# A change to a kernel

A Trainium2 kernel in raw Bass. Each change is traced through the code before it is run; then its result is given, and at the end why.

## The inputs

From the reference program:

~~~python
D_MODEL = 1024
BATCH = 1
SEQ = 512
DEPTH = 1
DEC_BATCH = 8
DEC_SEQ = 8
PAST_LEN = 4096
PAGE_SIZE = 128
HEAD_DIM = 64
N_HEADS_A = 8
WIDTH_A = N_HEADS_A * HEAD_DIM
MOBA_BLOCK = 256
MOBA_TOPK = 3
Q_CHUNK = 128
N_HEADS_B = 8
WIDTH_B = N_HEADS_B * HEAD_DIM
D_DECAY_LORA = 64
D_AAA_LORA = 64
D_GATE_LORA = 128
RWKV_PROJ = 3 * WIDTH_B + D_DECAY_LORA + D_AAA_LORA + D_GATE_LORA
PROJ_W = 3 * WIDTH_A + RWKV_PROJ + 2 * D_MODEL
D_FF = 2816
CONV_W = 3
RMS_EPS = 1e-6
GN_EPS = 64e-5
SPLIT_IN = (WIDTH_A, 2 * WIDTH_A, 3 * WIDTH_A, 3 * WIDTH_A + RWKV_PROJ)
SPLIT_B = (WIDTH_B, 2 * WIDTH_B, 3 * WIDTH_B, 3 * WIDTH_B + D_DECAY_LORA, 3 * WIDTH_B + D_DECAY_LORA + D_AAA_LORA)
kernel_name = 'hybrid_moba_rwkv7_convffn_step'
~~~

The reference program's inputs, by name, type and shape:

~~~text
x_prompt: float32 [1, 512, 1024]
x_sample: float32 [8, 8, 1024]
cache_k: float32 [1, 320, 128, 8, 64]
cache_v: float32 [1, 320, 128, 8, 64]
page_table: int32 [8, 32]
state_wkv: float32 [1, 8, 8, 64, 64]
state_tshift: float32 [1, 8, 1792]
state_conv: float32 [1, 8, 2, 5632]
ln1_g: float32 [1, 1024]
w_in: float32 [1, 1024, 5376]
w_br_a: float32 [1, 512, 1024]
mu: float32 [1, 1792]
w0: float32 [1, 512]
w2: float32 [1, 64, 512]
a0: float32 [1, 512]
a2: float32 [1, 64, 512]
g2: float32 [1, 128, 512]
k_k: float32 [1, 512]
k_a: float32 [1, 512]
r_k: float32 [1, 8, 64]
lnx_g: float32 [1, 512]
lnx_b: float32 [1, 512]
w_br_b: float32 [1, 512, 1024]
w_o: float32 [1, 1024, 1024]
ln2_g: float32 [1, 1024]
w_up: float32 [1, 1024, 5632]
conv_w: float32 [1, 3, 5632]
conv_b: float32 [1, 5632]
w_down: float32 [1, 2816, 1024]
lnf_g: float32 [1024]
~~~

## The kernel

This version passes the check below. Parts that the changes do not touch are left out, as marked.

~~~python
from contextlib import ExitStack
import numpy as np
import concourse.bass as bass
from concourse import mybir
F32 = mybir.dt.float32
F32R = mybir.dt.float32r
I32 = mybir.dt.int32
ALU = mybir.AluOpType
ACT = mybir.ActivationFunctionType
AX = mybir.AxisListType
P = 128
D = 1024
KT = D // P
SEQ = 512
DB, DT = 8, 8
NS = DB * DT
T = SEQ + NS
HALF = T // 2
HD = 64
HP = 4
WA = 512
NPB = 1792 // P
NG = D // P
# ... lines 24 to 30 left out
PAIRS = DB // 2
PER = NBLK + 1
STEPS = PAIRS * PER
# ... lines 34 to 37 left out
SAMPLE_POS = 7
CHUNK_STAGES = 17
# ... lines 40 to 44 left out
C = 64
NCH = SEQ // C
# ... lines 47 to 56 left out
W_GATE = 26
W_OUT = W_GATE + 3 * NG
# ... lines 59 to 68 left out
CV = {}
# ... lines 70 to 91 left out
    same = (s // DT) == (t // DT)
# ... lines 93 to 120 left out
class Line:
    def __init__(self, eng, sem, base=0):
        self.eng, self.sem, self.base, self.n = eng, sem, base, 0
    def did(self, ins):
        ins.then_inc(self.sem, 1)
        self.n += 1
        return ins
    def settle(self):
        self.eng.wait_ge(self.sem, self.base + self.n)
# ... lines 130 to 160 left out
def layout():
# ... lines 162 to 164 left out
    for i in range(STEPS):
        for part in range(4):
            now += ((5, 2)[i % PER == 0], 0, (12, 4)[i % PER == 0] + (12, 3)[(i + 1) % PER == 0], 0)[part]
            for _ in range(1 + part % 2):
                k = a // 3 % 4 + 1
                if part % 2 and a < 3 * UNITS and (i, part) not in unit_at and unit_free <= now + 5 and 48 * a <= 3 * UNITS * (i + 1):
# ... lines 171 to 175 left out
                    unit_at[i, part] = a
# ... lines 177 to 179 left out
                elif n < STAGES and (i, part) not in chunk_at and chunk_free <= now + (5 if last_unit is None else 8) and now + weight_of(n)[0] / 2 <= 40 + 16.5 * (4 * i + part + 1):
                    if n >= SAMPLE_POS * CHUNK_STAGES + 8 and (last_unit is None or i < last_unit + 4):
# ... lines 182 to 185 left out
                    chunk_at[i, part] = n
                    n += 1
    assert n == STAGES and a == 3 * UNITS, (n, a)
    return chunk_at, unit_at
CHUNK_AT, UNIT_AT = layout()
LAST_UNIT = max(i for i, part in UNIT_AT)
SAMPLE_END = max(i for (i, part), n in CHUNK_AT.items() if n < SAMPLE_POS * CHUNK_STAGES + SAMPLE_STAGES)
# ... lines 193 to 210 stand in the diff
          yT, kT_out, v_out, vs_out, wkvp, tsh_out, conv_out, wkvs):
    ctx = ExitStack()
    with ctx:
        with nc.sbuf_tensor("below_ptab", [P, ARENA], F32), nc.sbuf_tensor("ptab", [1, DB * NPG], I32) as ptab:
            pass
        placed = [0]
        def view(at, *shape, dtype=F32):
            placed[0] += 1
            n = int(np.prod(shape))
            assert at + n <= ARENA and at % ALIGN == 0, (at, n)
            with ExitStack() as scope:
                if at:
                    scope.enter_context(nc.sbuf_tensor(f"before{placed[0]}", [P, at], F32))
                v = scope.enter_context(nc.sbuf_tensor(f"buffer{placed[0]}_at{at}", [P, n], dtype))[:, :]
            if len(shape) == 2:
                return v.rearrange("p (a b) -> p a b", a=shape[0])
            if len(shape) == 3:
                return v.rearrange("p (a b c) -> p a b c", a=shape[0], b=shape[1])
            return v
        def split_view(at, *shape):
            return view(at, *shape, dtype=F32R)
        xh, xl = split_view(37760, KT, T), split_view(4608, KT, T)
        xh1 = split_view(17920, KT, T)
# ... lines 234 to 239 stand in the diff
        wlg = [split_view(27392 + 1024 * i, KT, P) for i in range(4)]
        oah, oal = split_view(4608, HP, T), split_view(13312, HP, T)
        ybh, ybl = split_view(6912, HP, T), split_view(15616, HP, T)
        mh, ml = split_view(22528, KT, T), split_view(17920, KT, T)
        wuh = [split_view(13312 + 1024 * i, KT, P) for i in range(2)]
        hhl = split_view(18176, NF, T)
        WD_AT = (15360, 9216, 10624, 12032)
        wdh = [split_view(a, KH, P) for a in (16768, 37760, 39168, 40576)]
        wdl = [split_view(a, KH, P) for a in WD_AT]
        ps = ctx.enter_context(nc.psum_tensor("ps", [P, 8, 512], F32))
# ... lines 250 to 259 left out
        yb = view(15616, HP, T)
        ub = [view(13312 + 600 * i, 600) for i in range(2)]
        df = view(13312 + 1200, 600)
# ... lines 263 to 269 stand in the diff
        vp = view(2304, 4, WA)
        vsm = view(42368, WA)
        rw = view(25088, 20, T)
        R, K, V, AL, BE = (rw[:, 4 * i:4 * i + 4, :] for i in range(5))
        wad = view(36608, T)
        gd = view(36608 + T, T)
        aa = view(37760, 2, HP, C)
        mm1 = view(38272, 2, HP, C)
        mkv = view(38784, 2, HP, C)
        bk = view(39296, 2, HP, C)
        tt = view(39808, 2, HP, C)
        amt = view(40320, LEVELS - 1, HP, C)
        xx = view(41600, HP, C)
        ww = view(41856, HP, C)
        uu = view(42112, HP, C)
# ... lines 285 to 287 left out
        at = [BASE]
# ... lines 289 to 299 left out
        w2a2, g2 = lo[:, 0:WA], lo[:, WA:2 * WA]
# ... lines 301 to 335 left out
        ident, ones, bones, causal = (cst[:, CV[n]:CV[n] + P] for n in ("ident", "ones", "bones", "causal"))
        geps = cst[:, CV["geps"]:CV["geps"] + 1]
        spread = cst[:, CV["spread"]:CV["spread"] + P]
# ... lines 339 to 350 left out
        def mpair(name, at=0):
            a = CV[name] + at
            return cst[:, a:a + 128].rearrange("p (a o b) -> p a o b", a=2, o=1).to_broadcast([P, 2, HP, C])
        def mone(name, at=0):
            a = CV[name] + at
            return cst[:, a:a + 64].rearrange("p (o b) -> p o b", o=1).to_broadcast([P, HP, C])
        def pcol(name, i):
            if isinstance(i, int):
                return pv[:, PV[name] + i:PV[name] + i + 1]
            return pv[:, bass.ds(i + PV[name], 1)]
# ... lines 361 to 366 left out
        def pair(b):
            return ps[:, 2 * b:2 * b + 2, 0:HALF]
        def lin(a):
            return a.rearrange("p (h n) -> p h n", h=2)
        def lin3(a):
            return a.rearrange("p o (h n) -> p (o h) n", h=2)
        def q4(bank, j=0):
            return ps[:, bank, 256 * j:256 * j + 256].rearrange("p (a b) -> p a b", a=HP)
        def q8(bank):
            return ps[:, bank, :].rearrange("p (c a b) -> p c a b", c=2, a=HP)
        def two_banks():
# ... lines 378 to 383 stand in the diff
            for hp in range(HP):
                for half in range(2):
                    yield hp, slice(64 * half, 64 * half + 64)
# ... lines 387 to 389 left out
        w_a, w_g, w_u, w_d = sems("w_in", 4), sems("w_gate", 3), sems("w_up", 4), sems("w_down", 4)
        w_hi, w_lo, xh_ready, xs_even, xs_odd, hh_hi, hh_lo, yb_split, oa_split, st_stored = (sem(n) for n in (
# ... lines 392 to 403 left out
        ch_g, ch_ev, ch_amt, ch_x, ch_xe, ch_d, ch_te, ch_w, ch_we, ch_u, ch_ue, ch_y, ch_ye, ch_s, st_ready = (sem(n) for n in (
            "c_gram", "c_gram_out", "c_levels", "c_x", "c_x_out", "c_d", "c_t", "c_w", "c_w_out", "c_u", "c_u_out",
            "c_y", "c_y_out", "c_s", "state_ready"))
        ss_ex, ss_w, ss_we, ss_u, ss_ue, ss_y, ss_s, ss_st = (sem(n) for n in (
            "ss_exp", "ss_w", "ss_w_out", "ss_u", "ss_u_out", "ss_y", "ss_s", "ss_state"))
        sa_q, sa_lg, sa_lo, sa_gs, sa_ex, sa_tp, sa_tc, sa_pv, sa_oe, sa_m, sa_w, sa_ob, sa_ot, sa_oo = (sem(n) for n in (
            "s_q", "s_logits", "s_lowest", "s_gate_sum", "s_exp", "s_transposed", "s_pt", "s_pv", "s_o_out", "s_least", "s_weights",
            "s_o", "s_ot", "s_oa"))
        gn_mm, gn_dev, gn_sq, gn_rt, gn_nm, gn_aff, gn_out, yb_hi = (sem(n) for n in (
            "gn_mm", "gn_deviation", "gn_sq", "gn_rt", "gn_normed", "gn_affine", "gn_out", "yb_hi"))
        ga_mm, m_done, ga_sig, gn_rc = sem("gate_mm"), sem("m_done"), sem("gate_sigmoid"), sem("gn_inverse")
        ga_free = sems("gate_free", 4)
        o_mm, h_done = sem("o_mm"), sem("h_done")
# ... lines 417 to 424 left out
        def _(e):
            def w_tile(n):
# ... lines 427 to 430 left out
                e.dma_start(wr[n % 4], w_in[IN_ORDER[n]]).then_inc(w_a[n % 4], 16)
# ... lines 432 to 466 left out
            for f in range(FILLS):
# ... lines 468 to 472 left out
                elif f == STATES_OUT:
                    e.wait_ge(ss_st, HP)
# ... lines 475 to 478 left out
                elif f == GATES_IN:
                    e.wait_ge(st_ready, NCH + 1)
                    e.dma_start(wkvp, st[:, :, :].rearrange("p a b -> p (a b)")).then_inc(st_stored, 16)
                    for s in range(2):
                        e.dma_start(wrg[s], w_in[26 + 8 * s]).then_inc(w_g[s], 16)
                    e.dma_start(wrg[2], w_br[0]).then_inc(w_g[2], 16)
                fill(f)
# ... lines 486 to 499 stand in the diff
                elif i >= 4:
                    e.wait_ge(o_mm, i - 3)
                e.dma_start(wrg[(i + 3) % 4], w_o[i]).then_inc(w_a[(i + 3) % 4], 16)
            def up_tiles(it):
                for s in range(4):
                    if it == 0:
                        e.wait_ge(o_mm, (1, 6, 6, 1)[s])
                    else:
                        e.wait_ge(up_mm, it * 4 + (s - 3))
                    e.dma_start(wr[s], tile_of(w_up, it * 2 + (s // 2 + NF * (s % 2)))).then_inc(w_u[s], 16)
            up_tiles(0)
            e.wait_ge(o_mm, KT)
# ... lines 512 to 527 left out
            e.wait_ge(st_stored, 16)
            e.wait_ge(stored, 16 * N_STORES)
        @block.tensor
        def _(e):
# ... lines 532 to 537 left out
            def halves_of(b):
                return [(ps[:, 2 * b + h, 0:HALF], slice(h * HALF, (h + 1) * HALF)) for h in range(2)]
            def padded_of(b):
                return [(ps[:, 2 * b, 0:256], slice(0, 256)), (ps[:, 2 * b + 1, 0:320], slice(256, T))]
            def project(outs, w, act, nk, done, k0=0, start=True, stop=True, a0=0, act_ready=None):
                for k in range(nk):
                    if act_ready is not None:
                        act_ready(a0 + k)
                    i = split_product(outs, (w[0][:, k0 + k, :], w[1][:, k0 + k, :]), (row_of(act[0], a0 + k), row_of(act[1], a0 + k)),
                                      start and k == 0, stop and k == nk - 1)
                i.then_inc(done, 1)
# ... lines 549 to 675 left out
            def gram(n, k):
# ... lines 677 to 680 left out
                if k == 0 and n:
                    e.wait_ge(ch_ye, n - (n > SAMPLE_POS))
                if k == 2:
                    e.wait_ge(st_ready, n + 1 - (n > SAMPLE_POS))
                if k == 0 and n == SAMPLE_POS + 1:
                    e.wait_ge(ss_st, HP)
# ... lines 687 to 711 left out
            def chunk_w(c):
                e.wait_ge(st_ready, c + 1)
                sA = AL[:, :, cols_of(c)]
                for a in range(2):
                    cols = slice(a * C, (a + 1) * C)
# ... lines 717 to 729 left out
            def chunk_y(c):
# ... lines 731 to 739 left out
                for a in range(2):
                    cols = slice(a * C, (a + 1) * C)
# ... lines 742 to 757 left out
            def sample_w(hp):
                if hp == 0:
                    e.wait_ge(s_s0, 16)
                cols = slice(hp * C, (hp + 1) * C)
# ... lines 762 to 774 left out
            def sample_y(hp):
                e.wait_ge(ss_ue, 1)
                cols = slice(hp * C, (hp + 1) * C)
# ... lines 778 to 786 left out
            def sample_s(hp):
                exu, exv = (ex[2], ex[3]) if hp % 2 == 0 else (ex[0], ex[1])
                e.wait_ge(ss_ex, 2 * HP + hp + 1)
                if hp >= 2:
                    e.wait_ge(ss_st, hp - 1)
# ... lines 792 to 859 left out
            def out_turn(p):
                e.wait_ge(sa_ob, p + 1)
                e.wait_ge(sa_oe, min(STEPS, PER * (p + 1) + 12))
                e.transpose(ps[:, 6, 0:P], acc[0], ident).then_inc(sa_ot, 1)
            def chunk_stage(n):
# ... lines 865 to 869 left out
                elif k < 4:
                    gram(number(c), k)
                elif k < 14:
# ... lines 873 to 917 stand in the diff
                if k0 == 0:
                    e.wait_ge(w_lo, W_GATE + gate_tile(c, s) + 1)
# ... lines 920 to 926 stand in the diff
                    i = split_product(halves_of(s), (wh[s][:, k, :], wlg[s][:, k, :]), (xh[:, k, :], xlg[:, k, :]), k == 0, k == KT - 1)
                if k1 == KT:
                    i.then_inc(ga_mm, 1)
            qk_step(0)
            for i in range(STEPS):
                if i:
                    turn_step(i)
                chunk_stage(CHUNK_AT.get((i, 0)))
                end_work(i, 0)
                attention(UNIT_AT.get((i, 1)))
                chunk_stage(CHUNK_AT.get((i, 1)))
# ... lines 938 to 940 left out
                if i + 1 < STEPS:
                    qk_step(i + 1)
                chunk_stage(CHUNK_AT.get((i, 2)))
# ... lines 944 to 947 left out
                chunk_stage(CHUNK_AT.get((i, 3)))
            def branches(c):
                e.wait_ge(w_lo, W_GATE + gate_tile(c, 2) + 1)
                for s, act in ((3, (ybh, ybl)), (2, (oah, oal))):
                    if c:
                        e.wait_ge(ga_free[s], c)
                    else:
# ... lines 955 to 961 stand in the diff
                    if c == 0:
                        out_turn(PAIRS - 1)
                    gate_part(c + 1, 1, 0, KT)
                branches(c)
            for i in range(KT):
                e.wait_ge(w_lo, W_OUT + i + 1)
                if i == 0:
                    e.wait_ge(ga_free[0], NG)
                elif i < 3:
                    e.wait_ge(ga_free[i], NG)
                else:
                    e.wait_ge(h_done, i - 2)
                project(halves_of(i % 3), (wh[i % 3], wlg[(i + 3) % 4]), (mh, ml), KT, o_mm,
                        act_ready=(lambda k: e.wait_ge(m_done, k + 1)) if i == 0 else None)
            for q in range(2 * NF):
                s = q % 4
                e.wait_ge(w_lo, W_UP + q + 1)
                if q < 3:
                    e.wait_ge(h_done, (7, 8, 6)[q])
# ... lines 981 to 984 left out
                project(padded_of(s), (wuh[s % 2], wl[s]), xs, KT, up_mm, act_ready=xn_split(2) if q == 0 else None)
                if q == 0:
                    e.wait_ge(ga_free[3], NG)
                    square_sums(1)
            for i, (c, h) in enumerate(HALVES):
# ... lines 990 to 995 left out
                project(halves_of(c % 3), (wdh[i % 4], wdl[i % 4]), (hhh, hhl), KH, dn_mm, start=(h == 0), stop=(h == 1),
# ... lines 997 to 1000 left out
        def _(e):
            def square_part(n, k):
                if k >= 3:
                    e.wait_ge(sq_sum, 6 * n + k - 2)
                e.activation(sqs[n][k % 2] if k else sqa[n], (x if n else x0)[:, k, :], ACT.Square).then_inc(sq_ready, 1)
            def root(n):
                e.wait_ge(ms_ready, n + 1)
                e.activation(rs, rs, ACT.Sqrt).then_inc(rt_ready, 1)
            def w_split(hi, raw, arrived, n):
                e.wait_ge(arrived, n)
                e.activation(hi[:, :, :], raw, ACT.Copy).then_inc(w_hi, 1)
# ... lines 1012 to 1017 left out
            for k in range(KT):
                e.wait_ge(s_x[k // 2], 16)
                e.activation(xh1[:, k, :], x0[:, k, :], ACT.Copy, scale=pcol("ln1", k)).then_inc(xh_ready, 1)
# ... lines 1021 to 1029 left out
            def lora_out(hp):
                for w, (dst, name) in enumerate(((AL, "w0"), (BE, "a0"))):
                    e.wait_ge(pr_w, 2 * hp + w + 1)
                    e.activation(lin(dst[:, hp, :]), pair(2 + w), ACT.Sigmoid, bias=pcol(name, hp)).then_inc(pr_sig, 1)
            def decays(hp):
# ... lines 1035 to 1038 left out
                e.activation(f, BE[:, hp, :], ACT.Identity, bias=omka[:, hp:hp + 1], scale=pcol("ka", hp)).then_inc(pr_exp, 1)
# ... lines 1040 to 1043 left out
                e.activation(total, total, ACT.Exp, scale=EM05).then_inc(pr_exp, 1)
            for m_ in range(NR + NQ):
# ... lines 1046 to 1051 left out
                elif 2 <= m_ < 6:
                    e.wait_ge(xm_done, m_)
                    e.activation(tmp[m_ - 2], K[:, m_ - 2, :], ACT.Square, scale=pcol("kk", m_ - 2)).then_inc(pr_sq, 1)
# ... lines 1055 to 1058 left out
                elif m_ == 7:
                    e.wait_ge(pr_mx, 1)
                    e.activation(knr, knr, ACT.Sqrt).then_inc(pr_rt, 1)
# ... lines 1062 to 1095 left out
            def weights(p):
                e.wait_ge(sa_m, p + 1)
                e.activation(wt, bm, ACT.Exp, bias=sc[:, 0:1], scale=-1.0).then_inc(sa_w, 1)
            def pt_out(i):
# ... lines 1100 to 1102 left out
                if i % PER == 0:
                    for s in range(2):
                        mine = slice(16 * s, 16 * s + 16)
# ... lines 1106 to 1111 left out
            def chunk_copies(n):
# ... lines 1113 to 1117 left out
                    e.activation(xx[:, :, :], q4(0), ACT.Copy).then_inc(ch_xe, 1)
                elif c is not None and k == 14:
                    e.wait_ge(ch_w, c + 1)
                    e.activation(by_bank(ww), two_banks(), ACT.Copy).then_inc(ch_we, 1)
# ... lines 1122 to 1142 stand in the diff
                    for k in range(2 * (i - LAST_CHUNK) - 2, 2 * (i - LAST_CHUNK)):
                        e.activation(xh[:, k, :], x[:, k, :], ACT.Copy, scale=pcol("ln1", k)).then_inc(xh_ready, 1)
# ... lines 1145 to 1159 stand in the diff
            exp_step(0)
            for i in range(STEPS):
                pt_out(i)
                attention(UNIT_AT.get((i - 1, 3)))
                chunk_copies(CHUNK_AT.get((i, 0)))
                end_work(i, 0)
                chunk_copies(CHUNK_AT.get((i, 1)))
                attention(UNIT_AT.get((i, 1)))
                o_out(i)
                if i + 1 < STEPS:
                    exp_step(i + 1)
                chunk_copies(CHUNK_AT.get((i, 2)))
                end_work(i, 2)
                chunk_copies(CHUNK_AT.get((i, 3)))
                if i > PER and i % PER == 2:
                    weights(i // PER - 1)
            weights(PAIRS - 1)
            def gate_sigmoid(c, s):
                e.wait_ge(ga_free[s], c + 1)
                e.activation(gt[c % 2][s], gt[c % 2][s], ACT.Sigmoid).then_inc(ga_sig, 1)
            for c in range(NG):
                for s in range(2):
# ... lines 1182 to 1189 stand in the diff
                square_part(1, c)
            for i in range(KT):
                if i < 3:
                    e.wait_ge(ga_mm, gate_products(NG - 1, i))
                else:
                    e.wait_ge(o_mm, i - 2)
                w_split(wh[i % 3], wrg[(i + 3) % 4], w_a[(i + 3) % 4], 16 * (i // 4 + 1 + (7, 7, 6, 6)[(i + 3) % 4]))
                if i >= 3:
                    h_out(i - 3)
            w_split(wuh[0], wr[0], w_u[0], 16)
            h_out(KT - 3)
            h_out(KT - 2)
            w_split(wuh[1], wr[1], w_u[1], 16)
# ... lines 1203 to 1207 left out
            for q in range(2 * NF):
# ... lines 1209 to 1214 left out
                e.activation(cc[s], cu[s][:, 2:594], ACT.Identity, bias=pcol("cb", col), scale=pcol("cw2", col)).then_inc(up_c0, 1)
# ... lines 1216 to 1236 left out
        def _(e):
            def w_split(n, lo, raw, hi):
                e.wait_ge(w_hi, n + 1)
                e.tensor_tensor(lo[:, :, :], raw, hi[:, :, :], ALU.subtract).then_inc(w_lo, 1)
# ... lines 1241 to 1245 left out
            def square_sum(n, k):
# ... lines 1247 to 1249 left out
                e.tensor_tensor(sqa[n], sqa[n], sqs[n][k % 2], ALU.add).then_inc(sq_sum, 1)
# ... lines 1251 to 1253 left out
            def decayed(hp):
# ... lines 1255 to 1259 left out
                e.tensor_tensor(R[:, hp, :], R[:, hp, :], up_to, ALU.mult).then_inc(pr_r, 1)
# ... lines 1261 to 1279 left out
                for l in range(LEVELS - 1):
                    i = e.tensor_tensor(amt[:, l, :, :], aa[:, 1, :, :], mone("lvl", 128 + 64 * l), ALU.mult)
                i.then_inc(ch_amt, 1)
# ... lines 1283 to 1290 stand in the diff
                    square_sum(1, i - 3)
            w_split(W_UP, wl[0], wr[0], wuh[0])
            square_sum(1, KT - 3)
            square_sum(1, KT - 2)
            w_split(W_UP + 1, wl[1], wr[1], wuh[1])
            e.wait_ge(o_mm, KT)
# ... lines 1297 to 1321 left out
        def _(e):
# ... lines 1323 to 1350 left out
            for k in range(1, KT - 1):
# ... lines 1352 to 1354 left out
                e.tensor_tensor(sqa[0], sqa[0], sqs[0][k % 2], ALU.add).then_inc(sq_sum, 1)
# ... lines 1356 to 1361 left out
            for j in range(2):
                cols = slice(256 * j, 256 * j + 256)
                for t4 in range(5):
                    bank = ((0, 1, 2, 3, 4), (6, 7, 0, 1, 2))[j][t4]
                    e.wait_ge(v_tile, 5 * j + t4 + 1)
                    if t4 < 4:
                        e.tensor_scalar(vp[:, t4, cols], ps[:, bank, 0:256], rsc[:, t4:t4 + 1], None, ALU.mult).then_inc(v_evac, 1)
                    else:
# ... lines 1370 to 1372 left out
                        e.tensor_copy(vsm[0:NS, cols], d).then_inc(v_evac, 1)
            SH = 2
            e.wait_ge(s_c1, 64)
            def shift(m_, dst):
# ... lines 1377 to 1387 left out
                e.scalar_tensor_tensor(out=dst[:, SEQ:T].rearrange("p (b n) -> p b n", b=DB),
                                       in0=df[:, 513:585].rearrange("p (b n) -> p b n", b=DB)[:, :, 0:8], scalar=mu,
                                       in1=u[:, 514:586].rearrange("p (b n) -> p b n", b=DB)[:, :, 0:8],
                                       op0=ALU.mult, op1=ALU.add).then_inc(xm_done, 1)
# ... lines 1392 to 1435 left out
            for m_ in range(NR + NQ):
# ... lines 1437 to 1440 left out
                else:
# ... lines 1442 to 1448 left out
                    else:
                        e.tensor_tensor(lin(kf[:, c - HP, :]), pair(m_ % 2), lin(rs), ALU.mult).then_inc(qk_out, 1)
                if m_ == 6:
                    e.wait_ge(pr_ss, 1)
                    e.tensor_scalar(lin(knr), pair(2), 1e-24, None, ALU.max).then_inc(pr_mx, 1)
                elif m_ == 8:
                    e.wait_ge(pr_rt, 1)
                    e.reciprocal(knr, knr).then_inc(pr_rc, 1)
# ... lines 1457 to 1480 left out
            e.sem_inc(st_ready, 1)
            e.sem_inc(pr_done, 1)
            def gram_out(n, k):
                masks = ("ms0", "ms1") if n == SAMPLE_POS else ("mp0", "mp1")
                e.wait_ge(ch_g, n * 4 + (k + 1))
                if k == 0:
# ... lines 1487 to 1493 left out
                    e.tensor_tensor(tt[:, :, :, :], tt[:, :, :, :], mpair("eye2"), ALU.add).then_inc(ch_te, 1)
# ... lines 1495 to 1501 left out
            def d_out(c, l):
                e.wait_ge(ch_d, products(c) + (l + 1))
                e.tensor_tensor(tt[:, :, :, :], tt[:, :, :, :], q8(2), ALU.add).then_inc(ch_te, 1)
# ... lines 1505 to 1509 left out
            def new_state(hp):
# ... lines 1511 to 1514 left out
                e.tensor_tensor(s0[:, hp, :, :], s0[:, hp, :, :],
                                lc[:, hp, 8:16].rearrange("p (b o) -> p b o", o=1).to_broadcast([P, DB, C]), ALU.mult).then_inc(ss_st, 1)
# ... lines 1517 to 1563 left out
            def low_step(i):
                p, j = i // PER, i % PER
                e.wait_ge(sa_lg, i + 1)
                if j == 0:
                    d = ps[:, 7, 0:NS]
                    e.tensor_tensor(d, d, cst[:, CV["newm"] + p * NS:CV["newm"] + (p + 1) * NS], ALU.add).then_inc(sa_gs, 1)
# ... lines 1570 to 1573 left out
            def gate_step(i):
                p, j = i // PER, i % PER
                if j:
                    e.wait_ge(sa_ex, i + 1)
                    e.tensor_reduce(gsum[p % 2][:, j - 1:j], ps[:, 7, 0:BLK], AX.X, ALU.add).then_inc(sa_gs, 1)
# ... lines 1579 to 1609 left out
            def combine(p, blocks):
# ... lines 1611 to 1621 left out
                if blocks[-1] == PER - 1:
                    e.wait_ge(own["acc"], (p + 1) * PER)
                    e.tensor_tensor(acc[0], acc[0], acc[1], ALU.add).then_inc(sa_ob, 1)
            def o_rows(p):
                e.wait_ge(sa_ot, p + 1)
# ... lines 1627 to 1633 left out
            def chunk_out(n):
# ... lines 1635 to 1644 left out
                elif k == 16:
                    e.wait_ge(ch_y, c + 1)
                    e.tensor_copy(by_bank(R[:, :, cols_of(c)]), two_banks()).then_inc(ch_ye, 1)
# ... lines 1648 to 1650 left out
                    e.tensor_tensor(st[:, :, :], st[:, :, :], lc[:, :, c:c + 1].to_broadcast([P, HP, C]), ALU.mult).then_inc(st_ready, 1)
# ... lines 1652 to 1659 left out
            def att_norm(u):
# ... lines 1661 to 1663 left out
                la.did(e.reciprocal(rin[:, j:j + 2], rsm[:, j:j + 2]))
                la.settle()
# ... lines 1666 to 1676 left out
                    att_max(a // 3)
                elif a % 3 == 2:
                    att_out(a // 3)
            def att_second(a):
# ... lines 1681 to 1717 stand in the diff
                    e.wait_ge(oa_hi, 1)
                    e.tensor_tensor(oal[:, :, 0:SEQ], oa[:, :, 0:SEQ], oah[:, :, 0:SEQ], ALU.subtract).then_inc(oa_split, 1)
                if (i, part) == (STEPS - 1, 0):
                    for hp in range(HP):
                        e.wait_ge(yb_hi, hp + 1)
                        e.tensor_tensor(ybl[:, hp, :], yb[:, hp, :], ybh[:, hp, :], ALU.subtract).then_inc(yb_split, 1)
                if (i, part) == (STEPS - 1, 2):
                    e.wait_ge(sa_pv, STEPS - 1)
                    gate_out(0, 0)
            def gate_out(c, s):
                e.wait_ge(ga_mm, gate_products(c, s))
                e.tensor_tensor(lin(gt[c % 2][s]), pair(s), lin(rs), ALU.mult).then_inc(ga_free[s], 1)
            low_step(0)
            for i in range(STEPS):
                p, j = i // PER - 1, i % PER
                att_second(UNIT_AT.get((i - 1, 3)))
                chunk_out(CHUNK_AT.get((i, 0)))
# ... lines 1735 to 1764 left out
            e.wait_ge(sa_oo, PAIRS + 1)
# ... lines 1766 to 1768 left out
            for c in range(NG):
# ... lines 1770 to 1773 left out
                for s, g in ((3, g1), (2, g0)):
                    e.wait_ge(ga_sig, 2 * c + s - 1)
                    e.wait_ge(ga_mm, gate_products(c, s))
                    e.tensor_tensor(lin(g), lin(g), pair(s), ALU.mult).then_inc(ga_free[s], 1)
# ... lines 1778 to 1784 left out
                e.tensor_tensor(ml[:, c, :], m[:, c, :], mh[:, c, :], ALU.subtract).then_inc(m_done, 1)
# ... lines 1786 to 1789 left out
            for c in range(KT):
                e.wait_ge(o_mm, c + 1)
                e.tensor_tensor(lin(x[:, c, :]), lin(x[:, c, :]), pair(c % 3), ALU.add).then_inc(h_done, 1)
# ... lines 1793 to 1807 left out
            def taps(q):
# ... lines 1809 to 1815 left out
                e.scalar_tensor_tensor(out=cc[s], in0=cu[s][:, 0:592], scalar=pcol("cw0", col), in1=cc[s],
                                       op0=ALU.mult, op1=ALU.add).then_inc(up_cv, 1)
# ... lines 1818 to 1837 left out
            for c in range(KT):
                e.wait_ge(dn_mm, finished[c])
                e.tensor_tensor(lin(x[:, c, :]), lin(x[:, c, :]), pair(c % 3), ALU.add).then_inc(y_done, 1)
# ... lines 1841 to 1849 left out
    def tiles(w, nk, cols=None):
# ... lines 1851 to 1869 left out
        "w_in": tiles(a["w_in"][0], KT),
        "w_br": np.concatenate([tiles(a["w_br_a"][0], HP), tiles(a["w_br_b"][0], HP)], axis=2),
        "w_o": tiles(a["w_o"][0], KT),
# ... lines 1873 to 1899 left out
~~~

## The check

Each version is built for the chip and then run in the instruction-level simulator with its race detector on. The run must end, and the outputs must be finite and agree with the reference within bounds. A version can fail by a data race, a semaphore race, a deadlock, NaN or inf, wrong values, a read of memory that it has not written, or a refusal by the build. The simulator fills memory that was never written with NaN and refuses most reads of bytes that still belong to an earlier tile.

## Change 1, to the kernel above

~~~diff
--- before.py
+++ after.py
@@ -193,18 +193,19 @@
 LAST_CHUNK = max(i for i, part in CHUNK_AT)
 def fill_behind(i):
     return next(f for f in range(FILLS) if fill_step(f) - RING >= i)
-GN_AT = {(LAST_CHUNK + 1 + k // 2, 2 * (k % 2)): k for k in range(9)}
+EARLY_T = (NCH - 1) * C
+LATE_T = T - EARLY_T
+EARLY_AT = {(max(i for (i, part), n in CHUNK_AT.items() if n < SAMPLE_POS * CHUNK_STAGES) + 1 + k, 2): k for k in range(10)}
+LATE_AT = {(LAST_CHUNK + 1 + k // 2, 2 * (k % 2)): k for k in range(7)}
 STATES_IN, STATES_OUT, X_IN, GATES_IN = (fill_behind(i + 1) for i in (LAST_UNIT, SAMPLE_END, SAMPLE_END + 1, LAST_CHUNK))
-GATE_AT = {(STEPS - 3, 0): (0, 0, 1), (STEPS - 3, 2): (0, 1, 4), (STEPS - 2, 0): (0, 4, 5), (STEPS - 2, 2): (0, 5, 8), (STEPS - 1, 0): (1, 0, 1),
-           (STEPS - 1, 2): (1, 1, 8)}
+GATE_AT = {(STEPS - 4, 2): (0, 0, 3), (STEPS - 3, 0): (0, 3, 4), (STEPS - 3, 2): (0, 4, 7), (STEPS - 2, 0): (0, 7, 8), (STEPS - 2, 2): (1, 0, 3),
+           (STEPS - 1, 0): (1, 3, 4), (STEPS - 1, 2): (1, 4, 8)}
 def gate_products(c, s):
     if s < 2:
         return 4 * c - 1 + s if c else 1 + s
     return 4 * c + (8 - s if c + 1 < NG else 6 - s)
 def gate_tile(c, s):
-    if s < 2:
-        return (s, 3 + s)[c] if c < 2 else 3 * c - 1 + s
-    return min(3 * c + 4, 3 * NG - 1) if c else 2
+    return 3 * c + s
 def unit_of(u):
     return u // 4, u % 4
 def build(nc, xin, kvcache, pages, s0t, sshift, sconv, pvec, consts, lora, w_in, w_br, w_o, w_up, w_down,
@@ -234,6 +235,9 @@
         wh1 = [split_view(22528 + 1024 * i, KT, P) for i in range(2)]
         wl = [split_view(9216 + 1024 * i, KT, P) for i in range(4)]
         wh = [split_view(a, KT, P) for i, a in enumerate((42368, 43392, 10368))]
+        wbh = [wh[2], split_view(36608, KT, P)]
+        wbl = [split_view(a, KT, P) for a in (29440, 30464)]
+        wrb = [view(a, KT, P) for a in (29440, 30464)]
         wvh = [view(25088 + 2048 * i, 2, KT, P, dtype=F32R) for i in range(2)]
         wvl = [view(9216 + 2048 * i, 2, KT, P, dtype=F32R) for i in range(2)]
         xlg = split_view(32000, KT, T)
@@ -263,7 +267,7 @@
         qf, kf = view(13312, HP, T), view(0, HP, T)
         tmp = [view(37760 + T * i, T) for i in range(8)]
         knr = view(43392, T)
-        dsq = [view(34304 + T * i, T) for i in range(4)]
+        dsq = view(34304, HP, T)
         wrg = [view(27392 + 1024 * i, KT, P) for i in range(4)]
         s0 = view(0, HP, DB, 64)
         ex = [view(2048 + 512 * i, DB, 64) for i in range(4)]
@@ -378,6 +382,8 @@
             return ps[:, 0:2, 0:2 * C].rearrange("p b (a n) -> p b a n", a=2)
         def by_bank(a):
             return a.rearrange("p (a b) n -> p b a n", b=2)
+        def late(bank):
+            return ps[:, bank, 0:HP * LATE_T].rearrange("p (a n) -> p a n", a=HP)
         def cols_of(c):
             return slice(SEQ, T) if c is None else slice(c * C, (c + 1) * C)
         def heads():
@@ -486,14 +492,13 @@
                 if f == 2:
                     e.wait_ge(qk_out, 2 * HP)
                     e.dma_start(kT_out, kf[:, :, :]).then_inc(k_stored, 16)
-            for c in range(1, NG + 1):
-                if c < NG:
-                    for s in range(2):
-                        e.wait_ge(ga_mm, gate_products(c - 1, s))
-                        e.dma_start(wrg[s], w_in[c + (26 + 8 * s)]).then_inc(w_g[s], 16)
+            for c in range(1, NG):
+                for s in range(2):
+                    e.wait_ge(ga_mm, gate_products(c - 1, s))
+                    e.dma_start(wrg[s], w_in[c + (26 + 8 * s)]).then_inc(w_g[s], 16)
                 if c > 1:
                     e.wait_ge(ga_mm, gate_products(c - 2, 2))
-                    e.dma_start(wrg[2], w_br[c - 1]).then_inc(w_g[2], 16)
+                e.dma_start(wrb[c % 2], w_br[c]).then_inc(w_g[2], 16)
             for i in range(KT):
                 if i in (1, 2, 3):
                     e.wait_ge(ga_mm, gate_products(NG - 1, i - 1))
@@ -873,45 +878,65 @@
                     (level_x, level_d)[k % 2](c, (k - 4) // 2)
                 else:
                     (chunk_w, chunk_u, chunk_y)[k - 14](c)
-            def head_sums(hp, w, act):
-                for h in range(2):
-                    i = e.matmul(ps[:, 2 * (hp % 2) + h, 0:HALF], w, act[:, h * HALF:(h + 1) * HALF], start=True, stop=True)
-                i.then_inc(gn_mm, 1)
-            def group_norm(k):
+            def early_sums(hp, w, act):
+                e.matmul(ps[:, 3 + hp % 2, 0:EARLY_T], w, act[:, 0:EARLY_T], start=True, stop=True).then_inc(gn_mm, 1)
+            def early_norm(k):
                 pair_ = range(2 * (k % 2), 2 * (k % 2) + 2)
                 if k < 2:
-                    e.wait_ge(ch_ye, NCH)
-                    e.wait_ge(ss_st, HP)
-                    e.wait_ge(st_ready, NCH + 1)
+                    e.wait_ge(ch_ye, NCH - 1)
                     e.wait_ge(at_oe, UNITS)
                     for hp in pair_:
                         if k:
                             e.wait_ge(gn_dev, hp - 1)
-                        head_sums(hp, bones, R[:, hp, :])
-                elif k == 2:
+                        early_sums(hp, bones, R[:, hp, :])
+                elif k == 3:
                     e.wait_ge(gn_sq, HP)
                     for hp in range(HP):
-                        for h in range(2):
-                            i = e.matmul(ps[32 * hp:32 * hp + 32, h, 0:HALF], bones[:, 48:80], dsq[hp][:, h * HALF:(h + 1) * HALF],
-                                         start=True, stop=True)
+                        i = e.matmul(ps[32 * hp:32 * hp + 32, 3, 0:EARLY_T], bones[:, 48:80], dsq[:, hp, 0:EARLY_T], start=True, stop=True)
                     i.then_inc(gn_mm, 1)
-                elif k in (4, 5):
+                elif k in (6, 7):
                     e.wait_ge(gn_rc, 2)
                     for hp in pair_:
-                        if k == 5:
+                        if k == 7:
                             e.wait_ge(gn_nm, hp - 1)
                         r = slice(32 * hp, 32 * hp + 32)
-                        head_sums(hp, spread[r, :], knr[r, :])
-                elif k in (6, 7):
+                        early_sums(hp, spread[r, :], knr[r, :])
+                elif k in (8, 9):
                     for hp in pair_:
-                        if k == 6:
+                        if k == 8:
                             e.wait_ge(gn_nm, hp + 3)
                         else:
                             e.wait_ge(gn_out, hp - 1)
-                        head_sums(hp, g2[:, hp * P:(hp + 1) * P], gd)
+                        early_sums(hp, g2[:, hp * P:(hp + 1) * P], gd)
+            def late_norm(k):
+                if k == 0:
+                    e.wait_ge(ch_ye, NCH)
+                    e.wait_ge(ss_st, HP)
+                    e.wait_ge(st_ready, NCH + 1)
+                    e.wait_ge(gn_out, HP)
+                    for hp in range(HP):
+                        i = e.matmul(late(3)[:, hp, :], bones, R[:, hp, EARLY_T:T], start=True, stop=True)
+                    i.then_inc(gn_mm, 1)
+                elif k == 2:
+                    e.wait_ge(gn_sq, HP + 1)
+                    for hp in range(HP):
+                        i = e.matmul(ps[32 * hp:32 * hp + 32, 4, 0:LATE_T], bones[:, 48:80], dsq[:, hp, EARLY_T:T], start=True, stop=True)
+                    i.then_inc(gn_mm, 1)
+                elif k == 4:
+                    e.wait_ge(gn_rc, 3)
+                    for hp in range(HP):
+                        r = slice(32 * hp, 32 * hp + 32)
+                        i = e.matmul(late(3)[:, hp, :], spread[r, :], knr[r, EARLY_T:T], start=True, stop=True)
+                    i.then_inc(gn_mm, 1)
+                elif k == 5:
+                    for hp in range(HP):
+                        i = e.matmul(late(4)[:, hp, :], g2[:, hp * P:(hp + 1) * P], gd[:, EARLY_T:T], start=True, stop=True)
+                    i.then_inc(gn_mm, 1)
             def end_work(i, part):
-                if (i, part) in GN_AT:
-                    group_norm(GN_AT[i, part])
+                if (i, part) in EARLY_AT:
+                    early_norm(EARLY_AT[i, part])
+                if (i, part) in LATE_AT:
+                    late_norm(LATE_AT[i, part])
                 if (i, part) in GATE_AT:
                     gate_part(0, *GATE_AT[i, part])
             def gate_part(c, s, k0, k1):
@@ -920,7 +945,7 @@
                     if c:
                         e.wait_ge(ga_free[s], c)
                     else:
-                        e.wait_ge(gn_out, s + 3)
+                        e.wait_ge(gn_nm, HP + 1)
                 for k in range(k0, k1):
                     if c == 0 and s == 0:
                         xn_split(1)(k)
@@ -955,7 +980,7 @@
                         e.wait_ge((oa_split, yb_split)[s - 2], (2, HP)[s - 2])
                         if s == 3:
                             e.wait_ge(sa_oo, PAIRS + 1)
-                    project(halves_of(s), (wh[2], wlg[2]), act, HP, ga_mm, k0=HP * (s - 2))
+                    project(halves_of(s), (wbh[c % 2], wbl[c % 2]), act, HP, ga_mm, k0=HP * (s - 2))
             for c in range(NG):
                 if c + 1 < NG:
                     gate_part(c + 1, 0, 0, KT)
@@ -1122,21 +1147,36 @@
                 elif c is not None and k == 15:
                     e.wait_ge(ch_u, c + 1)
                     e.activation(uu[:, :, :], q4(2), ACT.Copy).then_inc(ch_ue, 1)
-            def group_norm(k):
+            def early_norm(k):
                 if k == 2:
                     for hp in range(HP):
                         e.wait_ge(gn_dev, hp + 1)
-                        e.activation(dsq[hp], R[:, hp, :], ACT.Square).then_inc(gn_sq, 1)
+                        e.activation(dsq[:, hp, 0:EARLY_T], R[:, hp, 0:EARLY_T], ACT.Square).then_inc(gn_sq, 1)
                 elif k == 3:
                     e.wait_ge(gn_mm, HP + 1)
-                    e.activation(lin(knr), pair(0), ACT.Sqrt, bias=geps, scale=1.0 / HD).then_inc(gn_rt, 1)
-                elif k in (6, 7):
-                    for hp in range(2 * (k % 2), 2 * (k % 2) + 2):
+                    e.activation(knr[:, 0:EARLY_T], ps[:, 3, 0:EARLY_T], ACT.Sqrt, bias=geps, scale=1.0 / HD).then_inc(gn_rt, 1)
+                elif k in (7, 8):
+                    for hp in range(2 * (k - 7), 2 * (k - 7) + 2):
                         e.wait_ge(gn_nm, hp + 1)
-                        e.activation(R[:, hp, :], R[:, hp, :], ACT.Identity, bias=pcol("lb", hp), scale=pcol("lg", hp)).then_inc(gn_aff, 1)
+                        e.activation(R[:, hp, 0:EARLY_T], R[:, hp, 0:EARLY_T], ACT.Identity, bias=pcol("lb", hp),
+                                     scale=pcol("lg", hp)).then_inc(gn_aff, 1)
+            def late_norm(k):
+                if k == 1:
+                    e.wait_ge(gn_dev, HP + 1)
+                    e.activation(dsq[:, :, EARLY_T:T], R[:, :, EARLY_T:T], ACT.Square).then_inc(gn_sq, 1)
+                elif k == 2:
+                    e.wait_ge(gn_mm, 3 * HP + 3)
+                    e.activation(knr[:, EARLY_T:T], ps[:, 4, 0:LATE_T], ACT.Sqrt, bias=geps, scale=1.0 / HD).then_inc(gn_rt, 1)
+                elif k == 5:
+                    e.wait_ge(gn_nm, HP + 1)
+                    for hp in range(HP):
+                        e.activation(R[:, hp, EARLY_T:T], R[:, hp, EARLY_T:T], ACT.Identity, bias=pcol("lb", hp),
+                                     scale=pcol("lg", hp)).then_inc(gn_aff, 1)
             def end_work(i, part):
-                if (i, part) in GN_AT:
-                    group_norm(GN_AT[i, part])
+                if (i, part) in EARLY_AT:
+                    early_norm(EARLY_AT[i, part])
+                if (i, part) in LATE_AT:
+                    late_norm(LATE_AT[i, part])
                 if part == 2 and LAST_CHUNK < i <= LAST_CHUNK + KT // 2:
                     e.wait_ge(s_x[0], 32)
                     e.wait_ge(st_ready, NCH + 1)
@@ -1145,15 +1185,15 @@
                 if part == 2 and i in (STEPS - 5, STEPS - 4):
                     s = i - STEPS + 5
                     if s:
-                        e.wait_ge(gn_mm, 2 * HP + 1)
+                        e.wait_ge(gn_mm, 3 * HP + 4)
                     w_split(wh[s], wrg[s], w_g[s], 16)
                 if (i, part) == (STEPS - 3, 2):
                     e.wait_ge(sa_pv, STEPS - 2)
                     e.activation(oah[:, :, 0:SEQ], oa[:, :, 0:SEQ], ACT.Copy).then_inc(oa_hi, 1)
                 if (i, part) == (STEPS - 2, 2):
                     e.wait_ge(sa_pv, STEPS - 1)
+                    e.wait_ge(gn_out, HP + 1)
                     for hp in range(HP):
-                        e.wait_ge(gn_out, hp + 1)
                         e.activation(ybh[:, hp, :], yb[:, hp, :], ACT.Copy).then_inc(yb_hi, 1)
                 if (i, part) == (STEPS - 1, 0):
                     w_split(wh[2], wrg[2], w_g[2], 16)
@@ -1182,8 +1222,11 @@
                     gate_sigmoid(c, s)
                     if c + 1 < NG:
                         w_split(wh[s], wrg[s], w_g[s], 16 * (c + 2))
-                if c:
-                    w_split(wh[2], wrg[2], w_g[2], 16 * (c + 1))
+                if c == 0:
+                    e.wait_ge(sa_ot, PAIRS)
+                    e.wait_ge(st_stored, 16)
+                if c + 1 < NG:
+                    w_split(wbh[(c + 1) % 2], wrb[(c + 1) % 2], w_g[2], 16 * (c + 2))
             def h_out(c):
                 e.wait_ge(h_done, c + 1)
                 e.activation(xh[:, c, :], x[:, c, :], ACT.Copy, scale=pcol("ln2", c)).then_inc(xh_ready, 1)
@@ -1283,8 +1326,11 @@
             for n in range(NCH + 1):
                 stage(n)
             for n in range(3 * NG):
-                s = next(s for s in range(3) if n in [gate_tile(c, s) for c in range(NG)])
-                w_split(W_GATE + n, wlg[s], wrg[s], wh[s])
+                c, s = n // 3, n % 3
+                if s < 2:
+                    w_split(W_GATE + n, wlg[s], wrg[s], wh[s])
+                else:
+                    w_split(W_GATE + n, wbl[c % 2], wrb[c % 2], wbh[c % 2])
             for i in range(KT):
                 w_split(W_OUT + i, wlg[(i + 3) % 4], wrg[(i + 3) % 4], wh[i % 3])
                 if i >= 4:
@@ -1681,37 +1727,55 @@
                 if a is not None and a % 3 == 0:
                     att_norm(a // 3)
             gl = Line(e, own["gn"])
-            def group_norm(k):
+            def early_norm(k):
                 pair_ = range(2 * (k % 2), 2 * (k % 2) + 2)
                 if k < 2:
                     for hp in pair_:
                         e.wait_ge(gn_mm, hp + 1)
-                        e.scalar_tensor_tensor(out=lin(R[:, hp, :]), in0=pair(hp % 2), scalar=-1.0 / HD, in1=lin(R[:, hp, :]),
-                                               op0=ALU.mult, op1=ALU.add).then_inc(gn_dev, 1)
-                elif k == 3:
+                        e.scalar_tensor_tensor(out=R[:, hp, 0:EARLY_T], in0=ps[:, 3 + hp % 2, 0:EARLY_T], scalar=-1.0 / HD,
+                                               in1=R[:, hp, 0:EARLY_T], op0=ALU.mult, op1=ALU.add).then_inc(gn_dev, 1)
+                elif k in (4, 5):
                     e.wait_ge(gn_rt, 1)
-                    for h in range(2):
-                        cols = slice(h * HALF, (h + 1) * HALF)
-                        e.reciprocal(knr[:, cols], knr[:, cols]).then_inc(gn_rc, 1)
-                elif k in (5, 6):
-                    for hp in range(2 * (k - 5), 2 * (k - 5) + 2):
+                    cols = slice((k - 4) * (EARLY_T // 2), (k - 3) * (EARLY_T // 2))
+                    e.reciprocal(knr[:, cols], knr[:, cols]).then_inc(gn_rc, 1)
+                elif k in (6, 7):
+                    for hp in pair_:
                         e.wait_ge(gn_mm, HP + 2 + hp)
-                        e.tensor_tensor(lin(R[:, hp, :]), lin(R[:, hp, :]), pair(hp % 2), ALU.mult).then_inc(gn_nm, 1)
-                elif k in (7, 8):
-                    for hp in range(2 * (k - 7), 2 * (k - 7) + 2):
+                        e.tensor_tensor(R[:, hp, 0:EARLY_T], R[:, hp, 0:EARLY_T], ps[:, 3 + hp % 2, 0:EARLY_T], ALU.mult).then_inc(gn_nm, 1)
+                elif k in (8, 9):
+                    for hp in pair_:
                         e.wait_ge(gn_aff, hp + 1)
-                        gl.did(e.tensor_tensor(R[:, hp, :], R[:, hp, :], yb[:, hp, :], ALU.add))
+                        gl.did(e.tensor_tensor(R[:, hp, 0:EARLY_T], R[:, hp, 0:EARLY_T], yb[:, hp, 0:EARLY_T], ALU.add))
                         gl.settle()
                         e.wait_ge(gn_mm, 2 * HP + 2 + hp)
-                        e.tensor_tensor(lin(yb[:, hp, :]), lin(R[:, hp, :]), pair(hp % 2), ALU.mult).then_inc(gn_out, 1)
+                        e.tensor_tensor(yb[:, hp, 0:EARLY_T], R[:, hp, 0:EARLY_T], ps[:, 3 + hp % 2, 0:EARLY_T], ALU.mult).then_inc(gn_out, 1)
+            def late_norm(k):
+                if k == 0:
+                    e.wait_ge(gn_mm, 3 * HP + 2)
+                    e.scalar_tensor_tensor(out=R[:, :, EARLY_T:T], in0=late(3), scalar=-1.0 / HD, in1=R[:, :, EARLY_T:T],
+                                           op0=ALU.mult, op1=ALU.add).then_inc(gn_dev, 1)
+                elif k == 3:
+                    e.wait_ge(gn_rt, 2)
+                    e.reciprocal(knr[:, EARLY_T:T], knr[:, EARLY_T:T]).then_inc(gn_rc, 1)
+                elif k == 4:
+                    e.wait_ge(gn_mm, 3 * HP + 4)
+                    e.tensor_tensor(R[:, :, EARLY_T:T], R[:, :, EARLY_T:T], late(3), ALU.mult).then_inc(gn_nm, 1)
+                elif k == 6:
+                    e.wait_ge(gn_aff, 2 * HP)
+                    gl.did(e.tensor_tensor(R[:, :, EARLY_T:T], R[:, :, EARLY_T:T], yb[:, :, EARLY_T:T], ALU.add))
+                    gl.settle()
+                    e.wait_ge(gn_mm, 3 * HP + 5)
+                    e.tensor_tensor(yb[:, :, EARLY_T:T], R[:, :, EARLY_T:T], late(4), ALU.mult).then_inc(gn_out, 1)
             def end_work(i, part):
-                if (i, part) in GN_AT:
-                    group_norm(GN_AT[i, part])
+                if (i, part) in EARLY_AT:
+                    early_norm(EARLY_AT[i, part])
+                if (i, part) in LATE_AT:
+                    late_norm(LATE_AT[i, part])
                 if part == 2 and LAST_CHUNK < i <= LAST_CHUNK + KT // 2:
                     for k in range(2 * (i - LAST_CHUNK) - 2, 2 * (i - LAST_CHUNK)):
                         e.wait_ge(xh_ready, KT + k + 1)
                         if k == 4:
-                            e.wait_ge(gn_mm, HP + 1)
+                            e.wait_ge(gn_mm, 3 * HP + 3)
                         e.scalar_tensor_tensor(out=xlg[:, k, :], in0=x[:, k, :], scalar=pcol("ln1", k), in1=xh[:, k, :],
                                                op0=ALU.mult, op1=ALU.subtract).then_inc((xs_even, xs_odd)[k % 2], 1)
                 if (i, part) == (STEPS - 2, 0):
~~~

### Trace

1. The diff in order.
   - Constants: `EARLY_T` = 7·64 = 448 and `LATE_T` = 576−448 = 128. `EARLY_AT` has k 0..9, `LATE_AT` has k 0..6. `GATE_AT` moves earlier and `gate_tile` becomes 3c+s.
   - Buffers: `wbh` is `wh[2]` (10368) and 36608; `wbl` and `wrb` are at 29440 and 30464. `dsq` becomes one [4, 576] view at 34304. `late(bank)` is new.
   - DMA queue: `wrb[c % 2]` takes `w_br[c]` on `w_g[2]`.
   - Tensor: early sums go to banks 3 and 4, late sums to banks 3 and 4, and branches use `wbh`/`wbl`.
   - Scalar: `early_norm`, `late_norm`, new `gn_*` counts, and a `wbh` split after `sa_ot` and `st_stored`.
   - GpSimd: the split targets. Vector: both norms, and the `xlg` wait of 3·HP+3.

2. `gn_mm` counts. Early gives 4 sums (1..4), one variance (5), 4 spreads (6..9) and 4 gates (10..13). Late gives 14, 15, 16 and 17. The waits `HP + 1` = 5, `HP + 2 + hp` = 6..9, `2 * HP + 2 + hp` = 10..13, and 3·HP+2..3·HP+5 = 14..17 all name the right product. `gn_dev`, `gn_sq`, `gn_nm` and `gn_out` each reach 5, `gn_rt` reaches 2, `gn_rc` 3, and `gn_aff` 8 = `2 * HP`. The counts close.

3. Does `dsq` destroy live data? `rw` at 25088 holds five blocks of 2304, so BE is 34304..36608, exactly `dsq`, with the same [hp, column] layout. `dsq[:, hp, 0:EARLY_T]` covers only columns 0..447, chunks 0 to 6. The square waits `gn_dev`, which waits `gn_mm` from matmuls issued after chunk 6's products. The Trainium skill states that matmuls start and complete in program order. Columns 448..575 are written in late k=1, behind `ch_ye` NCH, `ss_st` HP and `st_ready` NCH+1. On printed lines this closes.

4. PSUM in the norms. An early sum is 448 fp32 and `late(3)` is 4·128 = 512 fp32, one bank each. The four late matmuls with `start=True` hit disjoint columns and none accumulates later, so cleared bits do no harm. Bank reuse: k=1 waits `gn_dev` hp−1; k=7 waits `gn_nm` hp−1; k=8 waits `gn_nm` hp+3 (hp=0 needs 3, the hp=2 read of bank 3); k=9 waits `gn_out` hp−1. Late k=0 waits `gn_out` HP. Gate (0,1) uses `pair(1)`, banks 2 and 3, and gate (0,0) has already waited `gn_nm` HP+1 = 5, after the last bank 3 read. This closes.

5. Could the early and late norms cross, or the tensor queue block on `at_oe`? That needs the step numbers from `layout()`, whose weights are left out, and the banks of the attention units are also left out. Nothing printed decides this.

6. `knr` (43392..43968) lies in `wh[1]`. Its split waits `gn_mm` 3·HP+4 = 16, the late spread that reads `knr` last. `xlg` for k=4 starts at 32000+4·576 = 34304, on `dsq`, and waits 15, the late variance product. Both close.

7. `wbh[1]` is 36608..37632, over `wad` and part of `gd` (37184..37760). `gd` is last read by late k=5. The scalar queue passed `gn_out` HP+1 before its split, and that output follows `gn_mm` 17. This closes.

8. New tile order: the splits are scalar (0,0), (0,1), (0,2), then for each c: tile (c+1,0), (c+1,1), (c+1,2). The GpSimd loop over n with c, s = n//3, n%3 matches, and `gate_tile` = 3c+s matches. `w_br[0]` still goes to `wrg[2]` = 29440 = `wrb[0]`. No ordering cycle is visible.

9. `w_g[2]` now serves two slots. For `w_br[1]` the scalar queue waits 32. `w_br[2]` is issued after `ga_mm` ≥ `gate_products(0, 2)` = 6, produced by `branches(0)`. That needs tile (0,2) and, by tensor order, tiles (1,0) and (1,1), but not the split of tile (1,2). So does anything order the wait of 32 before the issue of `w_br[2]`? No printed line does. The Trainium skill warns that with two DMAs in flight on one semaphore, partial counts of the later one can fill the earlier one's wait. In practice `w_br[1]` was issued at `ga_mm` ≥ 2, four products earlier, so it has probably landed. This is a possible semaphore fault.

10. The aliases at the end of the gate phase. `wrg[i]` is `view(27392 + 1024 * i, ...)`, so `wrg[2]` = 29440 and `wrg[3]` = 30464. `wrb` is `view(a, ...) for a in (29440, 30464)`. Hence `wrb[1]` and `wrg[3]` are the same 1024 columns, and `wbl[1]` and `wlg[3]` too. Who writes `wrg[3]` next? The load loop `for i in range(KT)` runs `e.dma_start(wrg[(i + 3) % 4], w_o[i])`. At i=0 that is `wrg[3]`.

11. Which wait covers i=0? `if i in (1, 2, 3)` waits `gate_products(NG - 1, i - 1)` and `elif i >= 4` waits `o_mm`. i=0 has neither. Previously `wrg[3]` held nothing in the gate phase. Now the last trip of the loop before it, c=7, waits `gate_products(6, 0)` = 23, `gate_products(6, 1)` = 24 and `gate_products(5, 2)` = 26, then issues `wrb[1]` from `w_br[7]`. The next instruction on that queue issues `w_o[0]` into the same bytes.

12. Is there any order between these two? They use `w_g[2]` and `w_a[3]`, and nothing waits between them. The Trainium skill says DMAs on one engine or queue are not ordered, only a completion semaphore orders them. So two writes of 30464..31488 are in flight together. Further, `w_split(wbh[1], wrb[1], w_g[2], 128)` and the GpSimd split for (7,2) read and rewrite those bytes as `wbl[1]`, and `branches(7)` reads `wbl[1]` until `ga_mm` 34. None of these is ordered with the `w_o[0]` transfer. This happens on every schedule.

13. The other three prefetches: i=1 and i=2 wait for gate (7,0) and (7,1), which read `wlg[0]` and `wlg[1]`; i=3 takes `wrg[2]`, last used as `wbl[0]` by `branches(6)`, and waits `gate_products(7, 2)`. Those are covered. Only i=0 is exposed.

14. Weighing. The unguarded `w_o[0]` load over `w_br[7]` is certain. The shared `w_g[2]` comes earlier in time but is ranked second. The undetermined `layout()` steps are third. The forecast is a data race on the buffer at 30464.

Verdict before the run: it fails with a data race (chance of passing: 5 in 100).

### Result

The version failed with a data race.

~~~text
PsumBankConflict: PSUM bank conflict (core 0): PE WRITE(ps) and the earlier PE WRITE(ps) both use PSUM bank 3, partitions 0-31, and nothing orders them: the earlier instruction is PE instruction #5449 and engine PE is only synchronized with PE instructions through #5445. PSUM collision: two Tensor Engine matmuls from different row tiles (stationary operands at SBUF partitions 0 and 32, tiling mode 32x128) write the same PSUM bank quadrant (partitions 0-127 and 0-127) without ordering. The PE array runs different row tiles of one tiling mode concurrently; on trn2 this is NRT error 1004 (PSUM_COLLISION) at 4 or more fp32 columns per matmul and silently wrong sums at 1-2 columns.
Prior Instruction I-10335 :  PE Matmult wait:S[gn_inverse]>=3 out=[dt.float32@ps_set+1536:[[4096, 128], [1, 128]]] in=[dt.float32@buffer69_at43392_set+448:[[576, 32], [1, 128]], dt.float32@buffer97_at44784_set+1600:[[3344, 32], [1, 128]]] start_tensor_calc=True stop_tensor_calc=True tile_size=(32, 128) tile_position=(0, 0) 
Current Instruction I-10336 :  PE Matmult out=[dt.float32@ps_set+1664:[[4096, 128], [1, 128]]] in=[dt.float32@buffer69_at43392_set+18880:[[576, 32], [1, 128]], dt.float32@buffer97_at44784_set+108608:[[3344, 32], [1, 128]]] start_tensor_calc=True stop_tensor_calc=True tile_size=(32, 128) tile_position=(32, 0) 
~~~

## Why change 1 failed

Another version passed the same check. Against the failing version (the hunks that bear on the fault; 5 others are left out):

~~~diff
--- before.py
+++ after.py
@@ -498,13 +496,13 @@
                     e.dma_start(wrg[s], w_in[c + (26 + 8 * s)]).then_inc(w_g[s], 16)
                 if c > 1:
                     e.wait_ge(ga_mm, gate_products(c - 2, 2))
-                e.dma_start(wrb[c % 2], w_br[c]).then_inc(w_g[2], 16)
+                e.dma_start(wrg[2 + c % 2], w_br[c]).then_inc(w_a[3] if c % 2 else w_g[2], 16)
             for i in range(KT):
-                if i in (1, 2, 3):
-                    e.wait_ge(ga_mm, gate_products(NG - 1, i - 1))
+                if i < 4:
+                    e.wait_ge(ga_mm, gate_products(*((NG - 1, 0), (NG - 1, 1), (NG - 2, 2), (NG - 1, 2))[i]))
                 elif i >= 4:
                     e.wait_ge(o_mm, i - 3)
-                e.dma_start(wrg[(i + 3) % 4], w_o[i]).then_inc(w_a[(i + 3) % 4], 16)
+                e.dma_start(wrg[i % 4], w_o[i]).then_inc(w_a[i % 4], 16)
             def up_tiles(it):
                 for s in range(4):
                     if it == 0:
@@ -926,7 +924,7 @@
                     e.wait_ge(gn_rc, 3)
                     for hp in range(HP):
                         r = slice(32 * hp, 32 * hp + 32)
-                        i = e.matmul(late(3)[:, hp, :], spread[r, :], knr[r, EARLY_T:T], start=True, stop=True)
+                        i = e.matmul(ps[:, hp, 0:LATE_T], spread[r, :], knr[r, EARLY_T:T], start=True, stop=True)
                     i.then_inc(gn_mm, 1)
                 elif k == 5:
                     for hp in range(HP):
@@ -1759,7 +1760,7 @@
                     e.reciprocal(knr[:, EARLY_T:T], knr[:, EARLY_T:T]).then_inc(gn_rc, 1)
                 elif k == 4:
                     e.wait_ge(gn_mm, 3 * HP + 4)
-                    e.tensor_tensor(R[:, :, EARLY_T:T], R[:, :, EARLY_T:T], late(3), ALU.mult).then_inc(gn_nm, 1)
+                    e.tensor_tensor(R[:, :, EARLY_T:T], R[:, :, EARLY_T:T], ps[:, 0:4, 0:LATE_T], ALU.mult).then_inc(gn_nm, 1)
                 elif k == 6:
                     e.wait_ge(gn_aff, 2 * HP)
                     gl.did(e.tensor_tensor(R[:, :, EARLY_T:T], R[:, :, EARLY_T:T], yb[:, :, EARLY_T:T], ALU.add))
~~~

In `late_norm`, k == 4 issues four matmuls back to back, `i = e.matmul(late(3)[:, hp, :], spread[r, :], knr[r, EARLY_T:T], ...)` with `r = slice(32 * hp, 32 * hp + 32)`. The operands start at partitions 0, 32, 64 and 96, so they are four row tiles, but `late(3)` puts all outputs in bank 3, 128 columns apart (message offsets 1536 and 1664). Only the first waits, on `gn_inverse` 3; I-10335 and I-10336 run with nothing between them.

The rule is in the message and the Trainium skill's PSUM page: different row tiles of one tiling mode may not write one bank and quadrant at once, even at disjoint columns. In-order start and completion does not separate them, because row tiles overlap. The old kernel had the same `spread[r, :]` products, but `head_sums` alternated bank pairs, and the second pair waited on `gn_nm`. The early half keeps this with `3 + hp % 2`.

The repair writes `ps[:, hp, 0:LATE_T]`, one bank per row tile, and reads `ps[:, 0:4, 0:LATE_T]`. That cures the collision. A chip would be harmed: the PSUM page measured error 1004 at 4 or more columns, and here there are 128.

The trace in hindsight. The outcome was reached by a wrong cause: steps 10 to 12 decided it on 30464, while the message names PSUM bank 3. Step 4 is false where it closes bank 3 with "none accumulates later, so cleared bits do no harm": it checked bits and reuse, not that k == 4 has row tiles 0, 32, 64 and 96. Step 12's "until ga_mm 34" is false: `gate_products(7, 2)` is 28 + 6 − 2 = 32. Step 14's "The forecast is a data race on the buffer at 30464" names the wrong fault. The unguarded `w_o[0]` load and the shared `w_g[2]` stand in the printed code, not run here. The passing version has neither: `w_o[0]` goes to `wrg[0]` behind a wait, and odd branch tiles count on `w_a[3]`. Step 5 rested on left-out lines.

To carry over. When matmuls of one tiling mode whose operands start at different 32-partition rows are packed together, check that each row tile has its own PSUM bank or its own quadrants, or that a wait or an explicit drain separates them; disjoint columns in one bank and quadrant are not enough.
